# A change to a kernel

A Trainium2 kernel in Tile. Each change is traced through the code before it is run; then its result is given, and at the end why.

## The inputs

From the reference program:

~~~python
D_MODEL = 1024
BATCH = 1
SEQ = 256
DEPTH = 2
N_BRANCH = 4
BRANCH_W = D_MODEL // 4
POOL_WINDOWS = (2, 4, 8, 16)
POOL_GW = BRANCH_W // len(POOL_WINDOWS)
CONV_W = 3
DA_HEADS = 4
DA_HEAD_DIM = BRANCH_W // (2 * DA_HEADS)
DA_V_DIM = 2 * DA_HEAD_DIM
ROPE_THETA = 10000.0
Q_BLOCK = 128
SG_CHUNK = 128
SG_GROUPS = 4
SG_GW = BRANCH_W // SG_GROUPS
N_GROUPS = 4
EXPERTS_PER_GROUP = 4
N_EXPERTS = N_GROUPS * EXPERTS_PER_GROUP
TOP_K = 2
EXPERT_HIDDEN = 256
IN_COLS = BRANCH_W + 3 * BRANCH_W + 3 * BRANCH_W + 2 * BRANCH_W + N_BRANCH * D_MODEL
LN_EPS = 1e-5
NEG_INF = -1e30
DEEPNORM_ALPHA = (2 * DEPTH) ** 0.25
DEEPNORM_BETA = (8 * DEPTH) ** -0.25
kernel_name = 'hybrid_gated_pool_conv_diffattn_sgmlp_hmoe'
_drawn_inputs = setup_inputs
def setup_inputs(seed: int = 0) -> dict:
    key = jax.random.key(seed)
    ks = jax.random.split(key, 32)
    f32 = jnp.float32
    L = DEPTH
    def nrm(k, shape, scale):
        return jax.random.normal(k, shape, f32) * scale
    return {
        'x': nrm(ks[0], (BATCH, SEQ, D_MODEL), 1.0),
        'w_in': nrm(ks[1], (L, D_MODEL, IN_COLS), D_MODEL ** -0.5),
        'pool_w': nrm(ks[2], (L, len(POOL_WINDOWS), POOL_GW, POOL_GW), POOL_GW ** -0.5),
        'pool_scale': 1.0 + nrm(ks[3], (L, BRANCH_W), 0.02),
        'conv_w': nrm(ks[4], (L, CONV_W, BRANCH_W), CONV_W ** -0.5),
        'lam_q1': nrm(ks[5], (L, DA_HEAD_DIM), 0.1),
        'lam_k1': nrm(ks[6], (L, DA_HEAD_DIM), 0.1),
        'lam_q2': nrm(ks[7], (L, DA_HEAD_DIM), 0.1),
        'lam_k2': nrm(ks[8], (L, DA_HEAD_DIM), 0.1),
        'subln_g': 1.0 + nrm(ks[9], (L, DA_V_DIM), 0.02),
        'sg_ln_g': 1.0 + nrm(ks[10], (L, BRANCH_W), 0.02),
        'sg_ln_b': nrm(ks[11], (L, BRANCH_W), 0.02),
        'sg_w': nrm(ks[12], (L, SG_GROUPS, SG_CHUNK, SG_CHUNK), SG_CHUNK ** -0.5),
        'sg_b': 1.0 + nrm(ks[13], (L, SG_GROUPS, SG_CHUNK), 0.02),
        'w_branch': nrm(ks[14], (L, N_BRANCH, BRANCH_W, D_MODEL), BRANCH_W ** -0.5),
        'w_o': nrm(ks[15], (L, D_MODEL, D_MODEL), D_MODEL ** -0.5 * DEEPNORM_BETA),
        'ln1_g': 1.0 + nrm(ks[16], (L, D_MODEL), 0.02),
        'ln1_b': nrm(ks[17], (L, D_MODEL), 0.02),
        'w_rg': nrm(ks[18], (L, D_MODEL, N_GROUPS), D_MODEL ** -0.5),
        'b_rg': nrm(ks[19], (L, N_GROUPS), 0.01),
        'w_re': nrm(ks[20], (L, N_GROUPS, D_MODEL, EXPERTS_PER_GROUP), D_MODEL ** -0.5),
        'b_re': nrm(ks[21], (L, N_GROUPS, EXPERTS_PER_GROUP), 0.01),
        'w_gate': nrm(ks[22], (L, N_EXPERTS, D_MODEL, EXPERT_HIDDEN), D_MODEL ** -0.5),
        'w_up': nrm(ks[23], (L, N_EXPERTS, D_MODEL, EXPERT_HIDDEN), D_MODEL ** -0.5),
        'w_down': nrm(ks[24], (L, N_EXPERTS, EXPERT_HIDDEN, D_MODEL), EXPERT_HIDDEN ** -0.5 * DEEPNORM_BETA),
        'ln2_g': 1.0 + nrm(ks[25], (L, D_MODEL), 0.02),
        'ln2_b': nrm(ks[26], (L, D_MODEL), 0.02),
    }
def setup_inputs(seed=0):
    import zlib
    import numpy as np
    out = dict(_drawn_inputs(seed))
    spreads = {}
    factors = {'pool_scale': 8.0,
     'lam_q1': 3.562,
     'lam_k1': 3.184,
     'lam_q2': 3.397,
     'lam_k2': 6.155,
     'subln_g': 7.321,
     'sg_ln_g': 31.405,
     'sg_ln_b': 29.984,
     'sg_b': 21.436,
     'b_rg': 6.313,
     'b_re': 25.624}
    for name, (base, spread) in spreads.items():
        noise = np.random.default_rng([zlib.crc32(name.encode()), seed]).standard_normal(out[name].shape)
        drawn = base * np.exp(spread * noise) if base else spread * noise
        out[name] = __import__('jax').numpy.asarray(drawn.astype(out[name].dtype))
    for name, factor in factors.items():
        out[name] = (out[name] * factor).astype(out[name].dtype)
    return out
~~~

## The kernel

This version passes the check below. Parts that the changes do not touch are left out, as marked.

~~~python
import math
from contextlib import ExitStack, nullcontext
import numpy as np
import concourse.bass as bass
import concourse.tile as tile
from concourse import mybir
from concourse._compat import with_exitstack
F32 = mybir.dt.float32
F32R = mybir.dt.float32r
BF16 = mybir.dt.bfloat16
I32 = mybir.dt.int32
AF = mybir.ActivationFunctionType
OP = mybir.AluOpType
AX = mybir.AxisListType
L = 2
S = 256
D = 1024
P = 128
KD = D // P
ALPHA = (2 * L) ** 0.25
EPS = 1e-5
NU = 81
SCALE = 32 ** -0.5
RAW = 4
SPL = 8
CAP = 64
NE = 16
NP = NE // 2
CYCLE = RAW + SPL
FIRST = CYCLE + 3
WARM = 10
FIRST_E = 33
C_COS, C_SIN, C_RC, C_IOTA, C_PERM, C_ID, C_REV, C_15 = 0, 256, 512, 544, 800, 928, 1056, 1060
C_N = 1076
W_PS, W_CW, W_SB, W_R, W_WS, W_PW, W_G1, W_B1 = 0, 2, 8, 12, 172, 684, 940, 948
W_N = 956
B_SUB, B_SG, B_SBB, B_R, B_LAM = 0, 256, 512, 768, 788
B_N = 916
def unit_names():
    n = [("p", c) for c in ("u", "vv", "v", "q", "k", "pool", "gb", "gc", "h")]
    for half in range(2):
        for bi, br in enumerate((0, 1, 3, 2)):
            n += [("t", br, half, 0), ("t", br, half, 1)]
            if bi % 2 == 0:
                n.append(("b", br, {0: 1, 3: 2}[br], half))
    n += [("o", kh, half) for kh in range(2) for half in range(2)]
    n += [("g", e, kh) if kh < 2 else ("d", e) for e in range(NE) for kh in range(3)]
    return n
@with_exitstack
def trunk(ctx: ExitStack, tc: tile.TileContext, x, xT, wu, rows, brow, lnp, cst, ut, out):
    nc = tc.nc
    V, A, G, T = nc.vector, nc.scalar, nc.gpsimd, nc.tensor
    dp = ctx.enter_context(tc.tile_pool(name="dp", bufs=1, space=bass.MemoryType.DRAM))
    x2d = dp.tile([P, 2, D], F32, name="x2d")
    cp = ctx.enter_context(tc.tile_pool(name="cp", bufs=1))
    raw_p = ctx.enter_context(tc.tile_pool(name="raw", bufs=RAW))
    sp_p = ctx.enter_context(tc.tile_pool(name="sp", bufs=SPL))
    mp = ctx.enter_context(tc.tile_pool(name="mp", bufs=1))
    big = ctx.enter_context(tc.tile_pool(name="big", bufs=1))
    sm = ctx.enter_context(tc.tile_pool(name="sm", bufs=2))
    ps_mm = ctx.enter_context(tc.tile_pool(name="ps_mm", bufs=4, space=bass.MemoryType.PSUM))
    ps_dn = ctx.enter_context(tc.tile_pool(name="ps_dn", bufs=2, space=bass.MemoryType.PSUM))
    ps_sm = ctx.enter_context(tc.tile_pool(name="ps_sm", bufs=2, space=bass.MemoryType.PSUM))
    uid = [0]
    def nm(s):
        uid[0] += 1
        return f"{s}{uid[0]}"
    def f32(ap):
        return ap.bitcast(F32)
    def split(src, hi, lo, eng=V):
        A.copy(hi, src)
        eng.tensor_tensor(lo, src, f32(hi), op=OP.subtract)
    def psum():
        return ps_mm.tile([P, 512], F32, tag="mm", name=nm("mm"))
    def psumd():
        return ps_dn.tile([P, 512], F32, tag="dn", name=nm("dn"))
    def psum2():
        return [psumd(), psumd()]
    def psums():
        return ps_sm.tile([P, 512], F32, tag="sm", name=nm("ps"))
    class Unit:
        def __init__(self, l, i, pieces=1, raw=None):
            self.raw = raw if raw is not None else raw_p.tile([P, 2048], F32, tag="raw", name=nm("raw"))
            for q in range(pieces):
                c = slice(q * 2048 // pieces, (q + 1) * 2048 // pieces)
                self.load = nc.sync.dma_start(self.raw[:, c], wu[l * NU + i][:, c])
            self.parts = {}
            self.pool = (0, 1) if l > 0 and i < 3 else (1,) if 3 <= i < 9 else ()
        def quarter(self, q):
            if q % 2 == 0:
                hl = sp_p.tile([P, 2, 1024], F32R, tag="sp", name=nm("sp"))
                self.parts[q // 2] = (hl[:, 0], hl[:, 1])
            c = slice(q % 2 * 512, q % 2 * 512 + 512)
            split(self.raw[:, q * 512:(q + 1) * 512], *(h[:, c] for h in self.parts[q // 2]))
        def half(self, q, eng=None):
            if q not in self.parts:
                eng = eng or (G if q in self.pool else V)
                hl = sp_p.tile([P, 2, 1024], F32R, tag="sp", name=nm("sp"))
                hi, lo = hl[:, 0], hl[:, 1]
                split(self.raw[:, q * 1024:(q + 1) * 1024], hi, lo, eng)
                self.parts[q] = (hi, lo)
            return self.parts[q]
        def views(self, q, k):
            w = 1024 // k
            hi, lo = self.half(q)
            return [(hi[:, i * w:(i + 1) * w], lo[:, i * w:(i + 1) * w]) for i in range(k)]
    def begin():
        xr = raw_p.tile([P, 2048], F32, tag="raw", name=nm("xr"))
        thi = big.tile([P, KD, S], F32R, tag="thi", name=nm("thi"))
        tlo = big.tile([P, KD, S], F32R, tag="tlo", name=nm("tlo"))
        u = Unit(0, 0, 0)
        for q in range(4):
            c = slice(q * 512, (q + 1) * 512)
            k = slice(q * 2, q * 2 + 2)
            nc.sync.dma_start(xr[:, c], xT[:, c])
            nc.sync.dma_start(u.raw[:, c], wu[0][:, c])
# ... lines 117 to 119 left out
    warm = mp.tile([P, 512], BF16, tag="T16b", name="warm")
    G.memset(warm, 0.0)
    pw_ = psumd()
    for _ in range(WARM):
        T.matmul(pw_, warm[:, :P], warm, start=True, stop=True)
    u_, *first = begin()
    early = [u_, Unit(0, 1, 2), Unit(0, 2), Unit(0, 3)]
    cs = cp.tile([P, C_N], F32, name="cs")
    utb = cp.tile([P, 2, P], BF16, name="utb")
# ... lines 129 to 131 left out
    oneb = cp.tile([P, P], BF16, name="oneb")
    G.memset(oneb, 1.0)
    onef = cp.tile([P, P], F32, name="onef")
# ... lines 135 to 142 left out
    identb = cp.tile([P, P], BF16, name="identb")
    G.tensor_copy(identb, ident)
    maskb = utb[:, 1, :]
    idr = cp.tile([P, P], F32R, name="idr")
    G.tensor_copy(idr, ident)
    def rstd_of(var, n, tag):
        v = sm.tile([P, n], F32, tag=tag + "v", name=nm("v"))
        V.tensor_scalar(v, var, EPS, None, op0=OP.add)
        y = sm.tile([P, n], F32, tag=tag + "y", name=nm("y"))
        V.tensor_scalar(y.bitcast(I32), v.bitcast(I32), -0.5, 1597463007.0, op0=OP.mult, op1=OP.add)
        hv = sm.tile([P, n], F32, tag=tag + "hv", name=nm("hv"))
        V.tensor_scalar(hv, v, -0.5, None, op0=OP.mult)
        for _ in range(3):
            a = sm.tile([P, n], F32, tag=tag + "a", name=nm("a"))
            if n == 1:
                V.scalar_tensor_tensor(a, y, hv[:, 0:1], y, op0=OP.mult, op1=OP.mult)
            else:
                V.tensor_tensor(a, y, y, op=OP.mult)
                V.tensor_tensor(a, a, hv, op=OP.mult)
            y2 = sm.tile([P, n], F32, tag=tag + "y2", name=nm("y2"))
            V.scalar_tensor_tensor(y2, a, 1.5, y, op0=OP.add, op1=OP.mult)
            y = y2
        return y
    def three(ps, pairs, first=True, last=True):
        n = len(pairs) * 3
        i = 0
        for ah, al, bh, bl in pairs:
            for a, b in ((ah, bh), (al, bh), (ah, bl)):
                T.matmul(ps, a, b, start=(first and i == 0), stop=(last and i == n - 1))
                i += 1
    def stats(src, tag, w):
        st = sm.tile([P, len(src), 6], F32, tag=tag + "st", name=nm("st"))
        for i, s_ in enumerate(src):
            V.bn_stats(st[:, i, :], s_)
        mv = sm.tile([P, 2], F32, tag=tag + "mv", name=nm("mv"))
        V.bn_aggr(mv, st)
        return mv, rstd_of(mv[:, 1:2], 1, tag)
    def manual():
        return tc.manual_schedule(engines={mybir.EngineType.PE, mybir.EngineType.Activation, mybir.EngineType.DVE})
    HS = [slice(0, 512), slice(512, 1024)]
    def load_norm(l, i):
        r = []
        for j in range(2):
            r.append(mp.tile([P, D], F32, tag="gate", bufs=2, name=nm("lnp")))
            nc.sync.dma_start(r[j], lnp[l, i + j].partition_broadcast(P))
        return r
    def residual(x1, t, half, ps):
        V.scalar_tensor_tensor(x1[:, t, HS[half]], x1[:, t, HS[half]], ALPHA, ps, op0=OP.mult, op1=OP.add)
    def tr4(src, t, half):
        tp = psums()
        for k in range(4):
            T.transpose(tp[:, k * P:(k + 1) * P], src[:, t, (half * 4 + k) * P:(half * 4 + k + 1) * P], ident)
        return tp.rearrange("p (k c) -> p k c", k=4)
    def row_to_channels(src, dst, t, half):
        A.copy(dst[:, half * 4:half * 4 + 4, t * P:(t + 1) * P], tr4(src, t, half))
    def row_to_parts(src, hi, lo, t, half):
        d = (slice(None), slice(half * 4, half * 4 + 4), slice(t * P, (t + 1) * P))
        split(tr4(src, t, half), hi[d], lo[d])
    class Norm:
        def __init__(self, st, mv=None):
            t_ = lambda s_, w=1: sm.tile([P, w], F32, tag="ln" + s_, name=nm("n" + s_))
            self.mv = mv
            if mv is None:
                self.mv = t_("mv", 2)
                V.bn_aggr(self.mv, st)
            self.v, self.y, self.hv, self.nmu, self.a = t_("v"), t_("y"), t_("hv"), t_("nmu"), t_("a")
            V.tensor_scalar(self.v, self.mv[:, 1:2], EPS, None, op0=OP.add)
            V.tensor_scalar(self.y.bitcast(I32), self.v.bitcast(I32), -0.5, 1597463007.0, op0=OP.mult, op1=OP.add)
            V.tensor_scalar(self.hv, self.v, -0.5, None, op0=OP.mult)
            if mv is None:
                V.tensor_scalar(self.nmu, self.mv[:, 0:1], -1.0, None, op0=OP.mult)
        def newton(self):
            V.scalar_tensor_tensor(self.a, self.y, self.hv[:, 0:1], self.y, op0=OP.mult, op1=OP.mult)
            V.scalar_tensor_tensor(self.y, self.a, 1.5, self.y, op0=OP.add, op1=OP.mult)
        def all(self):
            for _ in range(3):
                self.newton()
        def offset(self):
            self.nmr = sm.tile([P, 1], F32, tag="lnnmr", name=nm("nmr"))
            V.tensor_tensor(self.nmr, self.nmu, self.y, op=OP.mult)
        def scale(self, xs, g, src):
            return V.scalar_tensor_tensor(xs, src, self.mv[:, 0:1], g, op0=OP.subtract, op1=OP.mult)
        def shift(self, xs, b):
            return V.scalar_tensor_tensor(xs, xs, self.y[:, 0:1], b, op0=OP.mult, op1=OP.add)
    class Router:
        def __init__(self, nrm, sw, lg, t):
            self.nrm, self.sw, self.lg, self.t = nrm, sw, lg, t
        def new(self, s_, shape, dt=F32):
            return sm.tile([P] + shape, dt, tag="r" + s_, name=nm("r" + s_))
        def first(self, s_, src, w):
            m = self.new("m" + s_, [w])
            V.tensor_reduce(m, src, axis=AX.X, op=OP.max)
            yield
            c = self.new("c" + s_, [w, 4])
            V.tensor_tensor(c, src, m[:, :, None].to_broadcast([P, w, 4]), op=OP.is_equal)
            yield
            V.tensor_tensor(c, c, rev[:, None, :].to_broadcast([P, w, 4]), op=OP.mult)
# ... lines 240 to 267 left out
        def both(self):
            self.sel = self.new("sel", [16], BF16)
            V.tensor_tensor(self.sel, *(s_.rearrange("p g e -> p (g e)") for s_ in self.sels), op=OP.add)
        def slot(self, rk):
            self.s16 = self.new("s16", [16])
            V.scalar_tensor_tensor(self.s16, rk, 1.0, self.sel, op0=OP.add, op1=OP.mult)
# ... lines 274 to 304 left out
    def step(gen, n=1):
        for _ in range(n):
            next(gen, None)
    def finish(*gens):
        left = list(gens)
        while left:
            left = [g for g in left if next(g, left) is not left]
    def slots_tile():
        return mp.tile([P, S], F32R, tag="QT", bufs=2, name=nm("QT"))
    def act_tile():
        return mp.tile([P, 256], F32, tag="yc", bufs=2, name=nm("si"))
    def parts_tile():
        return mp.tile([P, 2, 512], F32R, tag="gate", bufs=2, name=nm("yy"))
    def expert_act(ps, gate, si=None):
        si = si or act_tile()
        A.activation(si, ps[:, 0:256], AF.Silu)
        V.scalar_tensor_tensor(si, ps[:, 256:512], gate, si, op0=OP.mult, op1=OP.mult)
        return si
    def parts_of(ps, yy=None):
        yy = parts_tile() if yy is None else yy
        split(ps, yy[:, 0], yy[:, 1])
        return yy
    def tail(l, x_in, mhi, mlo, rw, wg, sw, unit, last):
        tks = [slice(0, P), slice(P, 2 * P)]
        x1 = big.tile([P, 2, D], F32, tag="xtok", name=nm("x1"))
        nc.sync.dma_start(x1, x_in)
        gb1 = load_norm(l, 0)
        rT = big.tile([P, KD, S], F32, tag="acc", name=nm("rT"))
        xh = big.tile([P, 2, D], F32R, tag="thi", name=nm("xh"))
        xl = big.tile([P, 2, D], F32R, tag="tlo", name=nm("xl"))
        po = [[psum(), psum()] for _ in range(2)]
        wo = {}
        for kh in range(2):
            for half in range(2):
                u = unit()
                wo[kh, half] = u.views(0, 2) + u.views(1, 2)
        feed = [(e, j) for p in range(NP + 1) for e, j in
                ([(2 * p + i, j) for j in range(2) for i in range(2)] if p < NP else [])
                + ([(2 * p - 2 + i, 2) for i in range(2)] if p else [])]
        at = {f_: i for i, f_ in enumerate(feed)}
        us = []
        limit = len(feed) + (0 if last else 4)
        def look(n):
            while len(us) < min(n, limit):
                i = len(us)
                if i >= len(feed):
                    us.append(Unit(l + 1, i - len(feed)))
                else:
                    if i == 8:
                        two.append(mp.tile([P, 4096], F32, tag="T16a", name=nm("w2")))
                    if i in (8, 9):
                        r = two[0][:, (i - 8) * 2048:(i - 7) * 2048]
                    elif i == 10:
                        r = big.tile([P, 2048], F32, tag="acc", name=nm("w1"))
                    else:
                        r = None if (i if i < 8 else i - FIRST) % CYCLE in range(RAW) else sp_p.tile([P, 2048], F32, tag="sp", name=nm("wr"))
                    us.append(Unit(l, FIRST_E + 3 * feed[i][0] + feed[i][1], raw=r))
        two = []
        def raw(e, j):
            i = at[e, j]
            look(min(i + FIRST, FIRST + 8) if i < 11 else i + CYCLE)
            return us[i].raw
        def out_part(t, kh, half):
            three(po[t][half], [(mhi[:, 4 * kh + k, tks[t]], mlo[:, 4 * kh + k, tks[t]], *wo[kh, half][k]) for k in range(4)],
                  first=(kh == 0), last=(kh == 1))
        def res(t, half, st):
            residual(x1, t, half, po[t][half])
            V.bn_stats(st[:, half, :], x1[:, t, HS[half]])
        def parts(t, half, n_):
            xs = x1[:, t, HS[half]]
            A.activation(xs, xs, AF.Identity, bias=n_.nmr, scale=n_.y)
            split(xs, xh[:, t, HS[half]], xl[:, t, HS[half]], G)
        def logits(lg, t, ks):
            for k in ks:
                T.matmul(lg, rT[:, k, tks[t]], wg[:, k, 0:20], start=(k == 0), stop=(k == KD - 1))
        Q = [mp.tile([P, NE, CAP], F32R, tag="qk", bufs=2, name=nm("Q")) for _ in range(2)]
        rts = [None, None]
        def rank(t):
            rk = psums()[:, :16]
            if t == 1:
                T.matmul(rk, oneb, rts[0].sel, start=True, stop=False)
            for i in range(2):
                T.matmul(rk, utb[:, 0, :], rts[t].sels[i].rearrange("p g e -> p (g e)"), start=(t == 0 and i == 0), stop=(i == 1))
            rts[t].both()
            rts[t].slot(rk)
        def slots(t, e0, n):
            V.tensor_tensor(Q[t][:, e0:e0 + n, :], iota[:, None, :CAP].to_broadcast([P, n, CAP]),
                            rts[t].s16[:, e0:e0 + n, None].to_broadcast([P, n, CAP]), op=OP.is_equal)
        xg = [None, None]
        pgs = {}
        def gather(c, k, t):
            if xg[c] is None:
                xg[c] = mp.tile([P, KD, 512], F32, tag="T16b" if c == 0 else "T16a", name=nm("xg"))
            if t == 0:
                pgs[k] = psumd() if c or k == 4 else psums() if k == 5 else psum()
            for i, xx in enumerate((xh, xl)):
                T.matmul(pgs[k], xx[:, t, k * P:(k + 1) * P], Q[t][:, 8 * c:8 * c + 8, :].rearrange("p e s -> p (e s)"),
                         start=(t == 0 and i == 0), stop=(t == 1 and i == 1))
        def gathered(c, k):
            g_, b_ = rw[:, W_G1 + k:W_G1 + k + 1], rw[:, W_B1 + k:W_B1 + k + 1]
            if k % 2 == 0:
                A.activation(xg[c][:, k, :], pgs[k], AF.Identity, bias=b_, scale=g_)
            else:
                V.tensor_scalar(xg[c][:, k, :], pgs[k], g_, b_, op0=OP.mult, op1=OP.add)
        look(8)
        def keep_warm(q, n):
            ps = psumd()
            for _ in range(n):
                T.matmul(ps, idr, q[:, 0:8, :].rearrange("p e s -> p (e s)"), start=True, stop=True)
        with manual():
            st = [sm.tile([P, 2, 6], F32, tag=f"lnst{t}", name=nm("st")) for t in range(2)]
            out_part(0, 0, 0)
            out_part(0, 0, 1)
            out_part(0, 1, 0)
            res(0, 0, st[0])
            out_part(0, 1, 1)
            row_to_channels(x1, rT, 0, 0)
            res(0, 1, st[0])
            n0 = Norm(st[0])
            out_part(1, 0, 0)
            row_to_channels(x1, rT, 0, 1)
            lg0 = psumd()[:, :20]
            n0.all()
            n0.offset()
            parts(0, 0, n0)
            parts(0, 1, n0)
            logits(lg0, 0, range(KD))
            r0 = rts[0] = Router(n0, sw, lg0, 0)
            c0 = r0.choose()
            step(c0, 2)
            out_part(1, 1, 0)
            finish(c0)
            out_part(1, 0, 1)
            res(1, 0, st[1])
            rank(0)
            slots(0, 0, NE)
            row_to_channels(x1, rT, 1, 0)
            out_part(1, 1, 1)
            lg1 = psumd()[:, :20]
            logits(lg1, 1, range(4))
            res(1, 1, st[1])
            gather(0, 0, 0)
            row_to_channels(x1, rT, 1, 1)
            gather(0, 1, 0)
            gather(0, 2, 0)
            logits(lg1, 1, range(4, 8))
            n1 = Norm(st[1])
            n1.all()
            r1 = rts[1] = Router(n1, sw, lg1, 1)
            c1 = r1.choose()
            step(c1, 2)
            n1.offset()
            parts(1, 0, n1)
            parts(1, 1, n1)
            for k in (3, 4, 5):
                gather(0, k, 0)
            keep_warm(Q[0], 4)
            finish(c1)
            rank(1)
            slots(1, 0, 8)
            keep_warm(Q[0], 4)
            for k in range(4):
                gather(0, k, 1)
                gathered(0, k)
            for k in range(4, 8):
                if k > 5:
                    gather(0, k, 0)
                gather(0, k, 1)
                gathered(0, k)
            slots(1, 8, 8)
            finish(r0.gate(), r1.gate())
            gs = sm.tile([P, NP], F32, tag="gs", name=nm("gs"))
            key = sm.tile([P, 16], F32, tag="key", name=nm("key"))
            top = sm.tile([P, 8], F32, tag="top", name=nm("top"))
            topi = sm.tile([P, 8], I32, tag="topi", name=nm("topi"))
            ei = sm.tile([P, 8], I32, tag="ei", name=nm("ei"))
            def slot_gates():
                gp = psumd()[:, :NE * 2].rearrange("p (a b) -> p a b", b=4)
                for p_ in range(NP):
                    for t in range(2):
                        T.matmul(gp[:, p_, :], Q[t][:, 2 * p_:2 * p_ + 2, :].rearrange("p e s -> p (e s)"),
                                 rts[t].gh[:, 2 * p_:2 * p_ + 2, :].rearrange("p a b -> p (a b)"), start=(t == 0), stop=(t == 1))
                for j in range(2):
                    r = slice(j * CAP, (j + 1) * CAP)
                    V.tensor_reduce(gs[r, :], gp[r, :, 2 * j:2 * j + 2], axis=AX.X, op=OP.add)
            def counts():
                cn = psumd()[:, :16]
                for t in range(2):
                    T.matmul(cn, oneb, rts[t].sel, start=(t == 0), stop=(t == 1))
                V.scalar_tensor_tensor(key, cn, 16.0, down15, op0=OP.mult, op1=OP.add)
                V.max(top, key)
                V.tensor_copy(topi, top)
                V.tensor_scalar(ei, topi, 15, None, op0=OP.bitwise_and)
                V.tensor_scalar(ei, ei, -3, 45 + l * NU + FIRST_E, op0=OP.mult, op1=OP.add)
            def spare(i, base, q, gt):
                oh = sm.tile([P, 16], F32, tag="oh", name=nm("oh"))
                V.tensor_scalar(oh, key, top[:, i:i + 1], None, op0=OP.is_equal)
                for t in range(2):
                    sg = sm.tile([P, 2], F32, tag="osg", name=nm("osg"))
                    for j, v in enumerate((rts[t].s16, rts[t].g16)):
                        m = sm.tile([P, 16], F32, tag="om", name=nm("om"))
                        V.tensor_tensor(m, v, oh, op=OP.mult)
                        V.tensor_reduce(sg[:, 0:1] if j == 0 else gt[:, t:t + 1], m, axis=AX.X, op=OP.add)
                    V.tensor_scalar(q[t].rearrange("p (j s) -> p j s", j=2),
                                    iota[:, None, base:base + CAP].to_broadcast([P, 2, CAP]), sg[:, 0:1], None, op0=OP.is_equal)
            def fetch(i, ww, wd):
                eu = nc.values_load(ei[0:1, i:i + 1], engines=(mybir.EngineType.SP,), min_val=l * NU + FIRST_E,
                                    max_val=l * NU + FIRST_E + 45)
                for j, w in enumerate((ww[:, 0:2048], ww[:, 2048:4096], wd)):
                    nc.sync.dma_start(w, wu[bass.ds(eu + j, 1)].rearrange("a p c -> p (a c)"))
            def gu(p, kh, ps):
                w = [raw(2 * p + j, kh) for j in range(2)]
                for k in range(4):
                    for j in range(2):
                        c = (p % 4) * P + j * CAP
                        T.matmul(ps[j * CAP:(j + 1) * CAP, :], xg[p // 4][:, 4 * kh + k, c:c + CAP],
                                 w[j][:, k * 512:(k + 1) * 512], start=(kh == 0 and k == 0), stop=(kh == 1 and k == 3))
            def down(p, aT, pd, halves=(0, 1)):
                w = [raw(2 * p + j, 2) for j in range(2)]
                for half in halves:
                    for k in range(2):
                        for j in range(2):
                            c = slice(j * CAP, (j + 1) * CAP)
                            T.matmul(pd[half][c, :], aT[:, k, c], w[j][:, k * 1024 + half * 512:k * 1024 + (half + 1) * 512],
                                     start=(k == 0), stop=(k == 1))
            def scatter(p, qt, yy, halves=(0, 1), ts=(0, 1)):
                for half in halves:
                    for t in ts:
                        for i in range(2):
                            T.matmul(acc[t][half], qt[:, tks[t]], yy[half][:, i], start=(p == 0 and i == 0), stop=(p == NP - 1 and i == 1))
            def residual_parts(t):
                hl = big.tile([P, 2, D], F32R, tag="acc", name=nm("hl"))
                A.mul(hl[:, 0], x1[:, t, :], ALPHA)
                V.scalar_tensor_tensor(hl[:, 1], x1[:, t, :], ALPHA, f32(hl[:, 0]), op0=OP.mult, op1=OP.subtract)
                return hl
            def residual_mm(t, hl):
                for half in range(2):
                    for i in range(2):
                        T.matmul(acc[t][half], idr, hl[:, i, HS[half]], start=False, stop=False)
            def start(p):
                ps = psums()
                gu(p, 0, ps)
                return ps
            def turn(p, si, todo=None, qt=None):
                tp = psums()
                for t in range(2):
                    T.transpose(tp[:, tks[t]], f32(Q[t][:, 2 * p:2 * p + 2, :].rearrange("p e s -> p (e s)")), ident)
                if todo:
                    scatter(*todo)
                for j in range(2):
                    T.transpose(tp[:, S + j * P:S + (j + 1) * P], si[:, j * P:(j + 1) * P], ident)
                aT = mp.tile([P, 2, P], F32, tag="aT", bufs=2, name=nm("aT"))
                A.copy(aT, tp[:, S:].rearrange("p (j q) -> p j q", j=2))
                qt = qt or slots_tile()
                A.copy(qt, tp[:, :S])
                return qt, aT
            def end(p, ps, si=None):
                gu(p, 1, ps)
                return expert_act(ps, gs[:, p:p + 1], si)
            def out_(p, qt, aT):
                pd = [psumd(), psumd()]
                down(p, aT, pd)
                return p, qt, [parts_of(pd[half]) for half in range(2)]
# ... lines 568 to 572 left out
            for t in range(2):
                for half in range(2):
                    xs = x1[:, t, HS[half]]
                    V.tensor_tensor(xs, xs, gb1[0][:, HS[half]], op=OP.mult)
                    V.tensor_tensor(xs, xs, gb1[1][:, HS[half]], op=OP.add)
            acc = None
            todo = None
            more = {1: (0, 1, 2, 3), 2: (4, 5, 6, 7)}
            def pair(p, si, todo, ps=None):
                ps = ps or start(p + 1)
                qt, aT = turn(p, si)
                if todo:
                    scatter(*todo)
                si = end(p + 1, ps)
                for k in more.get(p, ()):
                    for t in range(2):
                        gather(1, k, t)
                    gathered(1, k)
                return si, out_(p, qt, aT)
            si, todo = pair(0, si, None)
            acc = [[psum(), psum()] for _ in range(2)]
            for p in range(1, 4):
                si, todo = pair(p, si, todo)
                if p == 1:
                    most = nc.values_load(topi[0:1, 0:1], min_val=0, max_val=16 * S + 15)
            oo = big.tile([P, 1040], F32, tag="tlo", name=nm("oo"))
# ... lines 599 to 601 left out
            ww = mp.tile([P, 4096], F32, tag="T16b", name=nm("ow"))
            wd = big.tile([P, 2048], F32, tag="thi", name=nm("od"))
        with tc.If(most > 16 * CAP + 15):
            fetch(0, ww, wd)
        with manual():
# ... lines 607 to 612 left out
            gb2 = big.tile([P, 2, D], F32, tag="acc", name=nm("lnp"))
# ... lines 614 to 618 left out
        def turn6():
            return turn(6, si, qt=qt)[1]
        def end6():
            end(7, ps, si7)
        def out6(aT, half):
            pd = {half: psumd()}
            down(6, aT, pd, (half,))
            parts_of(pd[half], yy[half])
        overflow(topi, most, spare, fetch, ww, wd, oo, fq, fg, x1, acc, (turn6, end6, out6))
        todo, si = (6, qt, yy), si7
        with manual():
            if last:
                A.activation(gs[:, 0:1], gs[:, 0:1], AF.Square)
            qt, aT = turn(7, si, (*todo, (0, 1), (0,)))
            pd = [psumd(), psumd()]
            down(7, aT, pd)
            yl_ = big.tile([P, 2, 2, 512], F32R, tag="xtok", name=nm("yl"))
# ... lines 636 to 639 left out
            for t in range(2):
                scatter(7, qt, yy, (0, 1), (t,))
            y = mp.tile([P, 2, D], F32, tag="T16a", name=nm("y"))
            if not last:
                nhi = big.tile([P, KD, S], F32R, tag="thi", name=nm("nhi"))
                nlo = big.tile([P, KD, S], F32R, tag="tlo", name=nm("nlo"))
            def split_next(n):
                for i in n if not last else ():
                    for q in range(2):
                        us[len(feed) + i].half(q, G)
            split_next((0, 1))
            if not last:
                keep_warm(Q[0], 18)
            st = [sm.tile([P, 2, 6], F32, tag=f"lnst{t}", name=nm("st")) for t in range(2)]
            def done(t, half):
                if last:
                    nc.sync.dma_start(out[t * P:(t + 1) * P, HS[half]], y[:, t, HS[half]])
                else:
                    row_to_parts(y, nhi, nlo, t, half)
            def scale(n_, t, half):
                n_.scale(y[:, t, HS[half]], gb2[:, 0, HS[half]], acc[t][half])
            def shift(n_, t, half):
                n_.shift(y[:, t, HS[half]], gb2[:, 1, HS[half]])
            def norm2(t):
                n_ = Norm(st[t])
                n_.newton()
                for half in range(2):
                    scale(n_, t, half)
                    n_.newton()
                for half in range(2):
                    shift(n_, t, half)
            for half in range(2):
                V.bn_stats(st[0][:, half, :], acc[0][half])
            if last:
                sq = sm.tile([P, 6], F32, tag="sq", name=nm("sq"))
                mv = sq[:, 4:6]
                for half in range(2):
                    A.activation(y[:, 1, HS[half]], acc[1][half], AF.Identity, accum_out=sq[:, half:half + 1])
                n0 = Norm(st[0])
                nmu = sm.tile([P, 1], F32, tag="nmu2", name=nm("nmu"))
                V.tensor_scalar(nmu, sq[:, 0:1], sq[:, 1:2], -1.0 / D, op0=OP.add, op1=OP.mult)
                n0.newton()
                for half in range(2):
                    A.activation(y[:, 1, HS[half]], acc[1][half], AF.Square, bias=nmu, accum_out=sq[:, 2 + half:3 + half])
                scale(n0, 0, 0)
                for half in range(2):
                    ys = y[:, 1, HS[half]]
                    A.activation(ys, acc[1][half], AF.Identity, bias=nmu)
                    G.tensor_tensor(ys, ys, gb2[:, 0, HS[half]], op=OP.mult)
                n0.newton()
                scale(n0, 0, 1)
                n0.newton()
                ys = y[:, 0, HS[0]]
                A.mul(ys, ys, n0.y)
                V.tensor_scalar(mv[:, 1:2], sq[:, 2:3], sq[:, 3:4], 1.0 / D, op0=OP.add, op1=OP.mult)
# ... lines 695 to 697 left out
                done(0, 1)
                G.tensor_tensor(ys, ys, gb2[:, 1, HS[0]], op=OP.add)
                n1.newton()
                n1.newton()
# ... lines 702 to 705 left out
                done(1, 1)
            else:
                norm2(0)
                for half in range(2):
                    V.bn_stats(st[1][:, half, :], acc[1][half])
                    done(0, half)
                split_next((2, 3))
# ... lines 713 to 715 left out
                nc.sync.dma_start(x2d, y)
        return None if last else (x2d, nhi, nlo, us[len(feed):])
    def overflow(topi, k0, spare, fetch, ww, wd, oo, q, gt, x1, acc, pair):
        tks = [slice(0, P), slice(P, 2 * P)]
        xs = oo[:, 0:512].rearrange("p (k s) -> p k s", k=KD)
        si = oo[:, 512:640]
        aT = oo[:, 640:768]
        yo = sp_p.tile([P, 2, 512], F32R, tag="sp", name=nm("yo"))
        qt = slots_tile()
        def chunk(i, base, pair=None):
            if i or base > CAP:
                fetch(i, ww, wd)
                spare(i, base, q, gt)
            pg = psumd()
            for k in range(KD):
                for t in range(2):
                    T.matmul(pg[:, k * CAP:(k + 1) * CAP], x1[:, t, k * P:(k + 1) * P], q[t][:, :CAP], start=(t == 0), stop=(t == 1))
            A.copy(xs, pg.rearrange("p (k s) -> p k s", k=KD))
            if pair:
                at = pair[0]()
            gp = psumd()[:, :1]
            for t in range(2):
                T.matmul(gp, q[t], gt[:, t:t + 1], start=(t == 0), stop=(t == 1))
            g_ = sm.tile([P, 1], F32, tag="og", name=nm("og"))
            V.tensor_copy(g_, gp)
            tp = psumd()[:, :S]
            for t in range(2):
                T.transpose(tp[:, tks[t]], q[t], ident)
            V.tensor_copy(qt, tp)
            ps = psumd()
            wv = ww.rearrange("p (k g j c) -> p k j g c", k=KD, g=2, j=2)
            for k in range(KD):
# ... lines 748 to 752 left out
            if pair:
                pair[2](at, 0)
            tp = psumd()[:, :P]
            T.transpose(tp, si, ident)
            A.copy(aT, tp)
            if pair:
                pair[2](at, 1)
            pd = psumd()
            for k in range(2):
                for j in range(2):
# ... lines 763 to 767 left out
            for t in range(2):
                for half in range(2):
                    r = slice(half * CAP, (half + 1) * CAP)
                    for i_ in range(2):
                        T.matmul(acc[t][half], qt[r, tks[t]], yy[r, i_], start=False, stop=False)
        def past(base, i):
            k_ = nc.values_load(topi[0:1, i:i + 1], min_val=0, max_val=16 * S + 15) if i or base > CAP else k0
            first = i == 0 and base == CAP
            with tc.If(k_ > 16 * base + 15) as c:
                with manual():
                    chunk(i, base, pair if first else None)
                if i == 0 and base + CAP < S:
                    past(base + CAP, 0)
# ... lines 781 to 789 left out
    def layer(l, x_in, thi, tlo, last, early):
        nxt_u = [0]
        def unit():
            i = nxt_u[0]
            nxt_u[0] += 1
            if i < len(early):
                return early[i]
            return Unit(l, i)
        lam_init = 0.8 - 0.6 * math.exp(-0.3 * l)
        tks = [slice(0, P), slice(P, 2 * P)]
        merged = big.tile([P, 2, D], F32, tag="acc", name=nm("acc"))
        mhi = mlo = None
        if True:
            us = [unit() for _ in range(2)]
            rw = big.tile([P, W_N], F32, tag="rw", name=nm("rw"))
            bc = big.tile([P, B_N], F32, tag="bc", name=nm("bc"))
            with tc.issue_after(early[3].load.ins) if l == 0 else nullcontext():
                nc.sync.dma_start(rw, rows[l])
                nc.sync.dma_start(bc, brow[l].partition_broadcast(P))
            misc = big.tile([P, 2048], F32, tag="xtok", name=nm("misc"))
# ... lines 810 to 812 left out
            ps = {}
            for i, q, t in [(i, q, t) for i in range(2) for q in range(4) for t in range(2)] if l == 0 else \
                    [(i, q, t) for t in range(2) for i in range(2) for q in range(4)]:
                if q == 0:
                    ps[i, t] = psum()[:, :256]
                w = us[i].views(q // 2, 4)[q % 2 * 2:q % 2 * 2 + 2]
                three(ps[i, t], [(thi[:, 2 * q + k, tks[t]], tlo[:, 2 * q + k, tks[t]], *w[k]) for k in range(2)],
                      first=(q == 0), last=(q == 3))
                if q == 3:
                    A.activation(uv[:, t, i * 256:(i + 1) * 256], ps[i, t], AF.Gelu_apprx_tanh)
            u = unit()
            pv = [psum()[:, :256] for _ in range(2)]
            for q in range(2):
                for t in range(2):
                    three(pv[t], [(thi[:, 4 * q + k, tks[t]], tlo[:, 4 * q + k, tks[t]], *w) for k, w in enumerate(u.views(q, 4))],
                          first=(q == 0), last=(q == 1))
            for t in range(2):
                A.copy(vt[:, t, :], pv[t])
            wr = rw[:, W_R:W_R + 160].rearrange("p (k c) -> p k c", k=KD)
            wg = big.tile([P, KD, 40], F32, tag="wg", name=nm("wg"))
            V.tensor_tensor(wg[:, :, 0:20], wr, rw[:, W_G1:W_G1 + 8, None].to_broadcast([P, KD, 20]), op=OP.mult)
            V.tensor_tensor(wg[:, :, 20:40], wr, rw[:, W_B1:W_B1 + 8, None].to_broadcast([P, KD, 20]), op=OP.mult)
            wsum = sm.tile([P, 40], F32, tag="wsum", name=nm("wsum"))
            V.tensor_reduce(wsum, wg.rearrange("p k c -> p c k"), axis=AX.X, op=OP.add)
            pw = psums()[:, :40]
            T.matmul(pw, onef, wsum, start=True, stop=True)
            sw = sm.tile([P, 40], F32, tag="sw", name=nm("sw"))
            V.tensor_copy(sw[:, 0:20], pw[:, 0:20])
            V.tensor_tensor(sw[:, 20:40], pw[:, 20:40], bc[:, B_R:B_R + 20], op=OP.add)
            def proj_ch():
                u = unit()
                res = [psum()[:, :S] for _ in range(2)]
                for q in range(2):
                    for j in range(2):
                        c = slice(j * P, (j + 1) * P)
                        three(res[j], [(w[0][:, c], w[1][:, c], thi[:, 4 * q + k, :], tlo[:, 4 * q + k, :])
                                       for k, w in enumerate(u.views(q, 4))], first=(q == 0), last=(q == 1))
                return res
            yhl = mp.tile([P, 2, 4, 2, S], F32R, tag="T16b", name=nm("yhl"))
            yh = [yhl[:, 0, b_] for b_ in range(4)]
            yl = [yhl[:, 1, b_] for b_ in range(4)]
            scr = mp.tile([P, 2 * 1024 + 4 * 272 * 2], F32, tag="T16a", name=nm("scr"))
            sc_n = [0]
            ct_n = [0]
            def ct():
                i = ct_n[0] % 4
                ct_n[0] += 1
                return scr[:, 2048 + i * 544:2048 + (i + 1) * 544].rearrange("p (j t) -> p j t", j=2)
            rot = []
            for name in ("q", "k"):
                res = proj_ch()
                src = mp.tile([P, 2, S], F32, tag="qk", bufs=2, name=nm("qk"))
# ... lines 865 to 873 left out
            def get_lam(after):
                pr = sm.tile([P, 2, 32], F32, tag="lam", name=nm("pr"))
# ... lines 876 to 878 left out
                ls = sm.tile([P, 2], F32, tag="ls", name=nm("ls"))
                V.tensor_reduce(ls, pr, axis=AX.X, op=OP.add)
                le = sm.tile([P, 2], F32, tag="le", name=nm("le"))
                with tc.issue_after(after.ins):
                    A.activation(le, ls, AF.Exp)
                lam = sm.tile([P, 1], F32, tag="lm", name=nm("lm"))
# ... lines 885 to 888 left out
            for t in range(2):
                nk = (t + 1) * P
                po = psums()[:, :256]
                for hp in range(2):
# ... lines 893 to 900 left out
                    mx = sm.tile([P, 2, 2], F32, tag="mx", name=nm("mx"))
# ... lines 902 to 907 left out
                    den = sm.tile([P, 2, 2], F32, tag="den", name=nm("den"))
# ... lines 909 to 924 left out
                    aT = mp.tile([P, 2, 256], F32, tag="aT", bufs=2, name=nm("aT"))[:, :, :nk]
# ... lines 926 to 931 left out
                sq = mp.tile([P, 256], F32, tag="yc", bufs=2, name=nm("sq"))
                A.activation(sq, po, AF.Square, scale=0.125)
                ssum = sm.tile([P, 4], F32, tag="ssum", name=nm("ssum"))
                V.tensor_reduce(ssum, sq.rearrange("p (h e) -> p h e", h=4), axis=AX.X, op=OP.add)
                rs = rstd_of(ssum, 4, "rms")
                yc = mp.tile([P, 256], F32, tag="yc", bufs=2, name=nm("yc"))
# ... lines 938 to 944 left out
            PADW = 16
# ... lines 946 to 996 left out
            for t in range(2):
                vv = uv[:, t, 256:]
                mv, rs = stats([vv], "sgl", 256)
                vn = mp.tile([P, 256], F32, tag="yc", bufs=2, name=nm("vn"))
# ... lines 1001 to 1003 left out
                yd = mp.tile([P, 256], F32, tag="yc", bufs=2, name=nm("yd"))
# ... lines 1005 to 1015 left out
            for half in range(2):
                wb = None
                for bi, br in enumerate((0, 1, 3, 2)):
                    g_ = mp.tile([P, 2, 512], F32, tag="gate", bufs=2, name=nm("gate"))
# ... lines 1020 to 1039 left out
                if half == 0:
                    mhl = mp.tile([P, 2, KD, S], F32R, tag="T16a", name=nm("mhl"))
# ... lines 1042 to 1054 left out
def constants():
    c = np.zeros((P, C_N), np.float32)
    half = 16
# ... lines 1058 to 1061 left out
    c[:, C_COS:C_COS + 256] = np.tile(co, (8, 1))
    c[:, C_SIN:C_SIN + 256] = np.tile(np.concatenate([-si, si], 0), (4, 1))
# ... lines 1064 to 1083 left out
COLS = {"pool": 0, "gb": 256, "gc": 512, "h": 768, "q": 1024, "k": 1280, "v": 1536, "u": 1792, "vv": 2048}
def kernel(**inputs):
    import concourse.bacc as bacc
    from concourse.bass_utils import run_bass_kernel_spmd
    I = {k: np.asarray(v) for k, v in inputs.items()}
    f = np.float32
    def kt(w):
        k = w.shape[0] // P
        return w.reshape(k, P, w.shape[1]).transpose(1, 0, 2).reshape(P, 2048)
# ... lines 1093 to 1116 left out
    for l in range(L):
# ... lines 1118 to 1128 left out
        brow[l, B_SUB:B_SUB + 256] = np.tile(I["subln_g"][l], 4)
# ... lines 1130 to 1146 left out
    for name, a in arrs.items():
        a = np.ascontiguousarray(a)
        arrays[f"in_{name}_dram"] = a
        args.append(nc.dram_tensor(f"in_{name}_dram", a.shape, mybir.dt.from_np(a.dtype), kind="ExternalInput").ap())
    args.append(nc.dram_tensor("out_0_dram", (S, D), F32, kind="ExternalOutput").ap())
# ... lines 1152 to 1156 left out
~~~

## The check

Each version is built for the chip and then run in the instruction-level simulator with its race detector on. The run must end, and the outputs must be finite and agree with the reference within bounds. A version can fail by a data race, a semaphore race, a deadlock, NaN or inf, wrong values, a read of memory that it has not written, or a refusal by the build. The simulator fills memory that was never written with NaN and refuses most reads of bytes that still belong to an earlier tile. Tile gives a tile its slot at its first write; tiles of one tag take their slots in the order in which the code first writes them, while other ready work may be reordered; a deadlock over slots is found when the kernel is built. The race detector takes semaphore waits and drains, with what follows from them, as order. Queue order serves between TensorE's matmuls and transposes, except in the row-tile case below; on another engine it does not order a compute instruction's write after an earlier compute instruction's read, whatever the distance. It also counts as data races, when nothing orders them, two engines on one PSUM bank and 32-partition quadrant, reads included; two matmuls from different row tiles of one tiling mode into one bank and quadrant; and two Pool instructions in which different Q7 cores both read or both write the same 16 partitions, the cores being counted from each operand's start partition. A wait on an engine's compute instruction covers its earlier compute instructions. Most reads of SBUF or PSUM bytes last written under another tensor's name are refused, padding included.

## Change 1, to the kernel above

~~~diff
--- before.py
+++ after.py
@@ -186,15 +186,13 @@
             r.append(mp.tile([P, D], F32, tag="gate", bufs=2, name=nm("lnp")))
             nc.sync.dma_start(r[j], lnp[l, i + j].partition_broadcast(P))
         return r
-    def residual(x1, t, half, ps):
-        V.scalar_tensor_tensor(x1[:, t, HS[half]], x1[:, t, HS[half]], ALPHA, ps, op0=OP.mult, op1=OP.add)
-    def tr4(src, t, half):
+    def tr4(src, t, half, ks=range(4)):
         tp = psums()
-        for k in range(4):
+        for k in ks:
             T.transpose(tp[:, k * P:(k + 1) * P], src[:, t, (half * 4 + k) * P:(half * 4 + k + 1) * P], ident)
-        return tp.rearrange("p (k c) -> p k c", k=4)
-    def row_to_channels(src, dst, t, half):
-        A.copy(dst[:, half * 4:half * 4 + 4, t * P:(t + 1) * P], tr4(src, t, half))
+        return tp.rearrange("p (k c) -> p k c", k=4)[:, ks[0]:ks[-1] + 1, :]
+    def row_to_channels(src, dst, t, half, ks=range(4)):
+        A.copy(dst[:, half * 4 + ks[0]:half * 4 + ks[-1] + 1, t * P:(t + 1) * P], tr4(src, t, half, ks))
     def row_to_parts(src, hi, lo, t, half):
         d = (slice(None), slice(half * 4, half * 4 + 4), slice(t * P, (t + 1) * P))
         split(tr4(src, t, half), hi[d], lo[d])
@@ -367,9 +365,15 @@
         def out_part(t, kh, half):
             three(po[t][half], [(mhi[:, 4 * kh + k, tks[t]], mlo[:, 4 * kh + k, tks[t]], *wo[kh, half][k]) for k in range(4)],
                   first=(kh == 0), last=(kh == 1))
-        def res(t, half, st):
-            residual(x1, t, half, po[t][half])
-            V.bn_stats(st[:, half, :], x1[:, t, HS[half]])
+        def out_quarter(t, half, q):
+            c = slice(q * 256, (q + 1) * 256)
+            three(po[t][half][:, c], [(mhi[:, 4 * kh + k, tks[t]], mlo[:, 4 * kh + k, tks[t]], wo[kh, half][k][0][:, c], wo[kh, half][k][1][:, c])
+                                      for kh in range(2) for k in range(4)])
+        def res(t, half, st, qs=(0, 1)):
+            c = slice(half * 512 + qs[0] * 256, half * 512 + qs[-1] * 256 + 256)
+            V.scalar_tensor_tensor(x1[:, t, c], x1[:, t, c], ALPHA, po[t][half][:, qs[0] * 256:qs[-1] * 256 + 256], op0=OP.mult, op1=OP.add)
+            for q in qs:
+                V.bn_stats(st[:, 2 * half + q, :], x1[:, t, half * 512 + q * 256:half * 512 + (q + 1) * 256])
         def parts(t, half, n_):
             xs = x1[:, t, HS[half]]
             A.activation(xs, xs, AF.Identity, bias=n_.nmr, scale=n_.y)
@@ -396,7 +400,7 @@
             if xg[c] is None:
                 xg[c] = mp.tile([P, KD, 512], F32, tag="T16b" if c == 0 else "T16a", name=nm("xg"))
             if t == 0:
-                pgs[k] = psumd() if c or k == 4 else psums() if k == 5 else psum()
+                pgs[k] = psumd() if c or k in (4, 6) else psums() if k == 5 else psum()
             for i, xx in enumerate((xh, xl)):
                 T.matmul(pgs[k], xx[:, t, k * P:(k + 1) * P], Q[t][:, 8 * c:8 * c + 8, :].rearrange("p e s -> p (e s)"),
                          start=(t == 0 and i == 0), stop=(t == 1 and i == 1))
@@ -407,12 +411,11 @@
             else:
                 V.tensor_scalar(xg[c][:, k, :], pgs[k], g_, b_, op0=OP.mult, op1=OP.add)
         look(8)
-        def keep_warm(q, n):
-            ps = psumd()
+        def keep_warm(q, n, ps):
             for _ in range(n):
                 T.matmul(ps, idr, q[:, 0:8, :].rearrange("p e s -> p (e s)"), start=True, stop=True)
         with manual():
-            st = [sm.tile([P, 2, 6], F32, tag=f"lnst{t}", name=nm("st")) for t in range(2)]
+            st = [sm.tile([P, 4, 6], F32, tag=f"lnst{t}", name=nm("st")) for t in range(2)]
             out_part(0, 0, 0)
             out_part(0, 0, 1)
             out_part(0, 1, 0)
@@ -434,20 +437,22 @@
             step(c0, 2)
             out_part(1, 1, 0)
             finish(c0)
-            out_part(1, 0, 1)
+            out_quarter(1, 1, 0)
             res(1, 0, st[1])
             rank(0)
+            row_to_channels(x1, rT, 1, 0)
             slots(0, 0, NE)
-            row_to_channels(x1, rT, 1, 0)
-            out_part(1, 1, 1)
+            out_quarter(1, 1, 1)
+            res(1, 1, st[1], (0,))
             lg1 = psumd()[:, :20]
             logits(lg1, 1, range(4))
-            res(1, 1, st[1])
+            row_to_channels(x1, rT, 1, 1, range(0, 2))
             gather(0, 0, 0)
-            row_to_channels(x1, rT, 1, 1)
+            res(1, 1, st[1], (1,))
+            row_to_channels(x1, rT, 1, 1, range(2, 4))
             gather(0, 1, 0)
+            logits(lg1, 1, range(4, 8))
             gather(0, 2, 0)
-            logits(lg1, 1, range(4, 8))
             n1 = Norm(st[1])
             n1.all()
             r1 = rts[1] = Router(n1, sw, lg1, 1)
@@ -456,18 +461,17 @@
             n1.offset()
             parts(1, 0, n1)
             parts(1, 1, n1)
-            for k in (3, 4, 5):
+            for k in (3, 4, 5, 6):
                 gather(0, k, 0)
-            keep_warm(Q[0], 4)
             finish(c1)
             rank(1)
             slots(1, 0, 8)
-            keep_warm(Q[0], 4)
+            keep_warm(Q[0], 4, psums())
             for k in range(4):
                 gather(0, k, 1)
                 gathered(0, k)
             for k in range(4, 8):
-                if k > 5:
+                if k > 6:
                     gather(0, k, 0)
                 gather(0, k, 1)
                 gathered(0, k)
@@ -649,7 +653,7 @@
                         us[len(feed) + i].half(q, G)
             split_next((0, 1))
             if not last:
-                keep_warm(Q[0], 18)
+                keep_warm(Q[0], 18, psumd())
             st = [sm.tile([P, 2, 6], F32, tag=f"lnst{t}", name=nm("st")) for t in range(2)]
             def done(t, half):
                 if last:
~~~

### Trace

1. The hunks in order.
 - H1: `residual` is deleted. `tr4` and `row_to_channels` gain `ks` (tag "sm" PSUM, `rT` slices).
 - H2: `out_quarter` is new (256 columns of `po[t][half]`). `res` gains `qs`, writing `st[:, 2*half+q]` and 256-column pieces of `x1`.
 - H3: `pgs[6]` for c=0 moves from tag "mm" to "dn".
 - H4: `keep_warm` takes its PSUM tile as an argument. `st` becomes [P,4,6].
 - H5: for t=1, half 1, `out_part` becomes two `out_quarter` calls. `res`, the transposes, the logits and the gathers are reordered.
 - H6: `gather(0,6,0)` moves before `finish(c1)`. One `keep_warm` goes, and the other uses `psums()`.
 - H7: the late `keep_warm` passes `psumd()`.

2. H1, slices. For `range(0,2)`, transposes k=0,1 write tp columns 0:256 from x1[:,1,512:768]. The returned view is `[:, 0:2, :]`, and the destination is rT[:, 4:6, 128:256]. For `range(2,4)`, tp columns 256:512 come from x1[:,1,768:1024]. The view is 2:4 and the destination rT[:, 6:8, 128:256]. The source and destination of `A.copy` are both [P,2,128]. The default gives 0:4 and 4:8, as before, and `row_to_parts` uses that default. Only the written half of each new tp is read, so no byte of an earlier tile is touched.

3. Is `residual` still called? Its only printed caller was `res`, which now carries the `V.scalar_tensor_tensor` inline. `residual_parts` and `residual_mm` are other names. For the omitted lines nothing can be said, but they are stated to be untouched parts of the program.

4. H2, arithmetic. `wo[kh, half]` is `u.views(0, 2) + u.views(1, 2)`: four (hi, lo) pairs 512 wide. Slicing with c gives 0:256 or 256:512. The eight tuples are kh=0 k=0..3, then kh=1 k=0..3, pairing mhi[:, 0..7] with the same weights as two `out_part` calls. `three` issues 24 matmuls, start at i=0 and stop at i=23, in the old kh order. All operands are F32R in SBUF and the output is fp32 inside one bank. The old t=1, half=1 pair, `out_part(1, 0, 1)` and `out_part(1, 1, 1)`, is covered once by q=0 and q=1, with no half missing or doubled.

5. Does the start of q=1 damage q=0? The Trainium skill's PSUM page says a first matmul clears the has_written bits of the whole 2 KiB bank but not its data. Quarter 0 ended at its own i=23 before quarter 1 begins, and nothing adds to columns 0:256 afterwards. The data stay and are read as they are, so the two groups are never open together.

6. Bank sharing: can `res(1, 1, st[1], (0,))` read columns 0:256 while q=1 writes 256:512? That would be VectorE against TensorE on one bank. In code order the read follows both quarters, and Tile serializes two engines on one bank of one tensor, not merely on overlapping columns. The read therefore waits for q=1. The second read, `(1,)`, is also VectorE, and no matmul writes that `po` tile between them.

7. Statistics. With qs=(0,1), half 0 writes st rows 0,1 and half 1 writes rows 2,3, covering x1 columns 0:256 through 768:1024. For t=1, `(0,)` gives row 2 with c = 512:768 and PSUM slice 0:256. `(1,)` gives c = 768:1024, slice 256:512 and row 3. `Norm(st[1])` follows both, so all 24 numbers are written before `V.bn_aggr`. Equal counts of 256 make the aggregate the same mean and variance up to rounding. The later `st` of [P,2,6] shares tag lnst{t} and is read only in its own 12 numbers, so the extra bytes of the larger slot stay unread. Growth is a few dozen bytes per buffer, four buffers; the full total depends on omitted tags.

8. H5, data order for t=1. `res(1, 0)` finishes x1 columns 0:512 before `row_to_channels(x1, rT, 1, 0)`. `logits(lg1, 1, range(4))` reads rT[:, 0:4, 128:256], which that copy wrote. Transposes of 4,5 follow `(0,)` and those of 6,7 follow `(1,)`. `logits(..., range(4, 8))` comes after both copies. lg1 starts at k=0 and stops at k=7 in a bank of its own, so the gathers interleaved with it cannot clear its bits. `parts(1, 1, n1)` overwrites x1 after the transposes, and Tile tracks that write-after-read.

9. Tag "mm", 4 slots, held by the four `po`. pgs[0] and pgs[1] need the two t=0 tiles, read by `res(0, ...)`. pgs[2] needs po[1][0], read by `res(1, 0)`. pgs[3] needs po[1][1], whose last read `(1,)` is earlier in the code. pgs[7] is now the only later one. It needs one of pgs[0..3], and `gathered(0, 0..3)` come before `gather(0, 7, 0)`. The four `acc` tiles come after every `gathered(0, k)`.

10. Tag "dn", 2 slots: lg0, lg1, pgs[4], pgs[6]. pgs[4] takes lg0's slot, read by c0, which is finished. pgs[6] needs lg1's slot, yet `finish(c1)` stands after it in the code. Is that a cycle? The reads of lg1 lie in `choose`, which is partly left out. The old first `keep_warm` asked for exactly that slot at exactly that point. More directly, the c1 work on VectorE needs lg1, `n1` and `sw`, and the matmuls behind them precede `gather(0, 6, 0)` on TensorE, so VectorE can reach the release even if lg1 is read after the second yield. No edge returns to gather 6.
 Both dn slots are then held until `gathered(0, 4)`. In between stand `rank(1)` and `keep_warm`, both on `psums()`, so neither asks for dn. `gather(1, k)`, `slot_gates` and `counts` come after `gathered(0, 6)`.

11. Tag "sm", 2 slots: rk0, tr(1,0), tr a, tr b, pgs[5], rk1, warm tile. rk0 is released by `slot(rk)`, and the transposes by their ScalarE copies. pgs[5] is held until `gathered(0, 5)`, so the rest use the other slot. rk1 takes it once tr b is copied, and the warm tile takes it after `rts[1].slot(rk)`, which needs only the rank matmuls. The warm matmuls therefore start after VectorE has read rk1, and `gather(0, k, 1)` follows. No other `psums()` falls before `gathered(0, 5)`. The warm tile is never read, and its start=True falls in a bank other than pgs[5]'s.

12. Correction to step 9's scope: the release of weights also moved. `wo[0, 1]` is now held until `out_quarter(1, 1, 1)`, where its last use used to be `out_part(1, 0, 1)`. `look(8)` gives units 4..7 tag "sp", but they can take the four slots of `wo[0, 0]` and `wo[1, 0]`, whose last uses, `out_part(1, 0, 0)` and `out_part(1, 1, 0)`, did not move. These waits end.

13. Engine order around rank(0): TensorE runs rank(0), tr(1,0), q=1, while VectorE runs `slot`, `slots(0, 0, NE)`, `(0,)`. tr(1,0) needs only `res(1, 0)`, which precedes rank(0)'s VectorE work. `gather(0, 0, 0)` needs Q[0] and xh/xl of t=0, produced earlier. tr b needs `(1,)`, which needs only q=1. No cycle.

14. H6 count: `gather(0, k, 0)` runs for k=3,4,5,6, then for 7 by `if k > 6`. Each k from 0 to 7 gets t=0 once and t=1 once, so every group starts and stops once. Both printed `keep_warm` calls pass the new argument; the second keeps `psumd()` where it used it before.

15. Forecast: no fault was found. The riskiest new access is `gather(0, 6, 0)` in the dn slot of lg1 ahead of `finish(c1)`; step 10 closes it, since VectorE's c1 work depends on nothing after that gather. Next is the VectorE read of the half-split `po[1][1]`, closed by the call order and bank-level serialization. What remains is the unseen part of `choose` and of the SBUF total. The version is expected to pass.

Verdict before the run: it passes the check (chance of passing: 88 in 100).

### Result

The version passed the check.

## Why change 1 passed

A near version deadlocked:

~~~text
DeadlockException: Deadlock detected!
Tile rw715_4401 (needed by I-4403, InstDMACopy from kernel.py::813) is waiting for a slot of tag 'rw' of pool 'big' (bufs=1); all of that tag's slots are held by rw12_148.
Tile raw382_2273 (needed by I-2274, InstDMACopy from kernel.py::86) is waiting for a slot of tag 'raw' of pool 'raw' (bufs=4); all of that tag's slots are held by raw278_1832, raw279_1834, raw280_1836, raw281_1838.
Tile wr390_2336 (needed by I-2337, InstDMACopy from kernel.py::86) is waiting for a slot of tag 'sp' of pool 'sp' (bufs=8); all of that tag's slots are held by wr282_1840, wr283_1842, wr284_1844, wr285_1846, wr378_2265, wr379_2267, wr380_2269, wr381_2271.
[cut]
~~~

From that version to this one:

~~~diff
--- before.py
+++ after.py
@@ -412,6 +412,5 @@
                 V.tensor_scalar(xg[c][:, k, :], pgs[k], g_, b_, op0=OP.mult, op1=OP.add)
         look(8)
-        def keep_warm(q, n):
-            ps = psumd()
+        def keep_warm(q, n, ps):
             for _ in range(n):
                 T.matmul(ps, idr, q[:, 0:8, :].rearrange("p e s -> p (e s)"), start=True, stop=True)
@@ -465,9 +464,8 @@
             for k in (3, 4, 5, 6):
                 gather(0, k, 0)
-            keep_warm(Q[0], 2)
             finish(c1)
             rank(1)
             slots(1, 0, 8)
-            keep_warm(Q[0], 4)
+            keep_warm(Q[0], 4, psums())
             for k in range(4):
                 gather(0, k, 1)
@@ -656,5 +654,5 @@
             split_next((0, 1))
             if not last:
-                keep_warm(Q[0], 18)
+                keep_warm(Q[0], 18, psumd())
             st = [sm.tile([P, 2, 6], F32, tag=f"lnst{t}", name=nm("st")) for t in range(2)]
             def done(t, half):
~~~

The tightest place is the "dn" PSUM tag, `bufs=2`. `pgs[4]` was already a `psumd()` tile, and the change makes `pgs[6]` one too. After `gather(0, 6, 0)` they hold both slots, and the first release is `gathered(0, 4)`, which needs `gather(0, 4, 1)`. That matmul stands after the warm matmuls in TensorE's manual order.

The near version kept `ps = psumd()` inside `keep_warm`. Its `keep_warm(Q[0], 2)` already asks for a third "dn" slot, and `keep_warm(Q[0], 4)` asks again. TensorE would wait on a slot that only its own later matmuls can free. The printed message names waits on `rw`, `raw` and `sp` and is cut before any "dn" line. They are likely downstream, since stalled TensorE work releases no weights, but the lines that differ leave only the warm tile's slot as the cause.

Here the first call is gone and the other is `keep_warm(Q[0], 4, psums())`. In "sm", also two slots, `pgs[5]` holds one. The other passes from the last transpose tile to the rank tile, freed by `rts[t].slot(rk)`, and then to the warm tile. None of these waits on `gather(0, k, 1)`.

The rule, a tile waiting at its first write for a slot of its tag, comes from the stated check and the message. The old kernel was protected because `pgs[6]` was a `psum()` tile allocated later.

The trace in hindsight. The forecast was right. Steps 10 and 11 decided it: no "dn" request falls between `gather(0, 6, 0)` and `gathered(0, 4)`, and the warm tile finds an "sm" slot. Step 15 ranks the slot taken from lg1 as riskiest; the near run points instead to the request after it, which step 10 covers only in passing.

Step 11 is false in "which needs only the rank matmuls": `slot` also reads `self.sel`, written by `rts[t].both()` on VectorE. That add precedes it there, so the conclusion stands.

The pass settles the build's space and slot doubts, including the SBUF total and the unseen part of `choose`. Step 10's reading of `choose` rested partly on left-out lines. Nothing here was run on a chip.

To carry over. When a change moves a long-lived PSUM tile to another tag and allocates it earlier, list every later request of that tag up to its first release, throwaway warm-up tiles included, and check that the release each such request needs does not depend on TensorE work placed after it.
